# A change to a kernel

A Trainium2 kernel in Tile. Each change is traced through the code before it is run; then its result is given, and at the end why.

## The inputs

From the reference program:

~~~python
D_MODEL = 2048
BATCH = 1
SEQ = 512
DEPTH = 1
MIX_WIDTH = D_MODEL
MLA_WIDTH = D_MODEL // 2
HGRN_WIDTH = MIX_WIDTH - MLA_WIDTH
MLA_HEADS = 8
MLA_V_DIM = MLA_WIDTH // MLA_HEADS
MLA_NOPE_DIM = 128
MLA_ROPE_DIM = 64
MLA_Q_RANK = D_MODEL // 4
MLA_KV_RANK = D_MODEL // 8
ROPE_BASE = 10000.0
Q_BLOCK = 128
HGRN_HEADS = 8
HGRN_KEY_DIM = 128
HGRN_VAL_DIM = HGRN_WIDTH // HGRN_HEADS
HGRN_QK_WIDTH = HGRN_HEADS * HGRN_KEY_DIM
HGRN_CHUNK = 64
D_FF = 4 * D_MODEL
NORM_EPS = 1e-6
N_MOD = 6
IN_WIDTH = MLA_Q_RANK + MLA_KV_RANK + MLA_ROPE_DIM + 3 * HGRN_QK_WIDTH + 2 * HGRN_WIDTH
kernel_name = "hymba_mla_hgrn2_adaln_encoder_layer"
_drawn_inputs = setup_inputs
def setup_inputs(seed: int = 0) -> dict:
    key = jax.random.key(seed)
    ks = jax.random.split(key, 24)
    f32 = jnp.float32
    def nrm(k, shape, fan_in, s=1.0):
        return jax.random.normal(k, shape, f32) * (s * fan_in ** -0.5)
    def gain(k, shape):
        return 1.0 + 0.05 * jax.random.normal(k, shape, f32)
    offs = jax.random.randint(ks[2], (BATCH, 1), 0, 1024, dtype=jnp.int32)
    positions = (jnp.arange(SEQ, dtype=jnp.int32)[None, :] + offs).astype(jnp.int32)
    return {
        "x": jax.random.normal(ks[0], (BATCH, SEQ, D_MODEL), f32),
        "c": jax.random.normal(ks[1], (BATCH, D_MODEL), f32),
        "positions": positions,
        "w_mod": nrm(ks[3], (DEPTH, D_MODEL, N_MOD * D_MODEL), D_MODEL, 0.5),
        "b_mod": 0.01 * jax.random.normal(ks[4], (DEPTH, N_MOD * D_MODEL), f32),
        "pre_mix_g": gain(ks[5], (DEPTH, D_MODEL)),
        "post_mix_g": gain(ks[6], (DEPTH, D_MODEL)),
        "pre_mlp_g": gain(ks[7], (DEPTH, D_MODEL)),
        "post_mlp_g": gain(ks[8], (DEPTH, D_MODEL)),
        "w_in": nrm(ks[9], (DEPTH, D_MODEL, IN_WIDTH), D_MODEL),
        "q_norm_g": gain(ks[10], (DEPTH, MLA_Q_RANK)),
        "kv_norm_g": gain(ks[11], (DEPTH, MLA_KV_RANK)),
        "w_uq": nrm(ks[12], (DEPTH, MLA_Q_RANK, MLA_HEADS * (MLA_NOPE_DIM + MLA_ROPE_DIM)), MLA_Q_RANK),
        "w_ukv": nrm(ks[13], (DEPTH, MLA_KV_RANK, MLA_HEADS * (MLA_NOPE_DIM + MLA_V_DIM)), MLA_KV_RANK),
        "hgrn_norm_g": gain(ks[14], (DEPTH, HGRN_VAL_DIM)),
        "hgrn_lb_logits_fwd": 0.1 * jax.random.normal(ks[15], (DEPTH + 1, HGRN_QK_WIDTH), f32),
        "hgrn_lb_logits_bwd": 0.1 * jax.random.normal(ks[16], (DEPTH + 1, HGRN_QK_WIDTH), f32),
        "w_out": nrm(ks[17], (DEPTH, MIX_WIDTH, D_MODEL), MIX_WIDTH),
        "w_up": nrm(ks[18], (DEPTH, D_MODEL, D_FF), D_MODEL),
        "w_down": nrm(ks[19], (DEPTH, D_FF, D_MODEL), D_FF),
    }
def setup_inputs(seed=0):
    import zlib
    import numpy as np
    out = dict(_drawn_inputs(seed))
    spreads = {}
    factors = {'b_mod': 3.315,
     'post_mix_g': 3.703,
     'pre_mlp_g': 3.606,
     'post_mlp_g': 3.915,
     'q_norm_g': 8.0,
     'kv_norm_g': 8.0,
     'hgrn_norm_g': 17.537,
     'hgrn_lb_logits_fwd': 3.898,
     'hgrn_lb_logits_bwd': 4.306}
    for name, (base, spread) in spreads.items():
        noise = np.random.default_rng([zlib.crc32(name.encode()), seed]).standard_normal(out[name].shape)
        drawn = base * np.exp(spread * noise) if base else spread * noise
        out[name] = __import__('jax').numpy.asarray(drawn.astype(out[name].dtype))
    for name, factor in factors.items():
        out[name] = (out[name] * factor).astype(out[name].dtype)
    return out
~~~

## The kernel

This version passes the check below. Parts that the changes do not touch are left out, as marked.

~~~python
from contextlib import ExitStack
import numpy as np
import concourse.bass as bass
import concourse.tile as tile
from concourse import mybir
from concourse.masks import make_identity
from concourse._compat import with_exitstack
F32 = mybir.dt.float32
F32R = mybir.dt.float32r
I32 = mybir.dt.int32
U32 = mybir.dt.uint32
AF = mybir.ActivationFunctionType
ALU = mybir.AluOpType
AX = mybir.AxisListType
PSUM = bass.MemoryType.PSUM
DRAM = bass.MemoryType.DRAM
P = 128
S = 512
NT = S // P
D = 2048
KD = D // P
FF = 8192
HEADS = 8
EPS = 1e-6
O_Q, O_KV, O_HQ, O_FF, O_FB, O_HI, O_HG = 0, 512, 832, 1856, 2880, 3904, 4928
SM_SCALE = 192.0 ** -0.5
LEVELS = [1, 2, 4, 8, 16, 32, 64]
MAGIC = 12582912.0
PRI = 4000
def _pieces(value, n):
    out, rest = [], np.float64(value)
    for _ in range(n):
        p = np.array([rest], np.float32)
        p.view(np.uint32)[:] &= np.uint32(0xFFFFF000)
        out.append(float(p[0]))
        rest = rest - np.float64(p[0])
    return out
@with_exitstack
def encoder_layer(ctx: ExitStack, tc: tile.TileContext, a, out):
    nc = tc.nc
    def pool(name, bufs=1, **kw):
        return tc.tile_pool(name=name, bufs=bufs, reuse_waits="tile", **kw)
    def ap(t, off, dims):
        return bass.AP(t.tensor, t.offset + off, [list(t.ap[0])] + [list(d) for d in dims])
    const = ctx.enter_context(pool("const"))
    stream = ctx.enter_context(pool("stream", 3))
    small = ctx.enter_context(pool("small", 2))
    banks = {}
    def psum(n_mm, n_sd):
        if banks:
            banks["ctx"].close()
        banks["ctx"] = ExitStack()
        banks["mm"] = banks["ctx"].enter_context(pool("mm", n_mm, space=PSUM))
        banks["sd"] = banks["ctx"].enter_context(pool("sd", n_sd, space=PSUM))
# ... lines 55 to 58 left out
    w_mod, w_in, w_uq, w_ukv = a["w_mod"][0], a["w_in"][0], a["w_uq"][0], a["w_ukv"][0]
    w_out, w_up, w_down = a["w_out"][0], a["w_up"][0], a["w_down"][0]
    x2_d = dram.tile([S, D], F32, name="x2_d")
    def mmt(name):
        return banks["mm"].tile([P, 512], F32, tag="mm", name=name)
    def sdt(name):
        return banks["sd"].tile([P, 512], F32, tag="sd", name=name)
    ident = const.tile([P, P], F32, name="ident")
    make_identity(nc, ident)
    ones = const.tile([P, P], F32, name="ones")
    nc.vector.memset(ones, 1.0)
    eps = const.tile([P, 1], F32, name="eps")
    nc.vector.memset(eps, EPS)
    cols = const.tile([P, 112], F32, name="cols")
    cols2 = const.tile([P, 38], F32, name="cols2")
    cond = const.tile([P, KD], F32, name="cond")
    lbA = const.tile([P, 16], F32, name="lbA")
    lbN = const.tile([P, 16], F32, name="lbN")
    lbB = const.tile([P, 16], F32, name="lbB")
    hgb = const.tile([P, P], F32, name="hgb")
    cosT = const.tile([P, NT, 64], F32, name="cosT")
    sinT = const.tile([P, NT, 64], F32, name="sinT")
    hs = const.tile([P, KD], F32, name="hs")
    hb = const.tile([P, KD], F32, name="hb")
    hs2 = const.tile([P, KD], F32, name="hs2")
    hb2 = const.tile([P, KD], F32, name="hb2")
    def rows(v, lo, hi):
        return v[0, lo * P:hi * P].rearrange("(r p) -> r p", p=P)
    with pool("setup") as sp:
        st1 = sp.tile([112, P], F32, name="st1")
        st2 = sp.tile([38, P], F32, name="st2")
        with tc.high_priority(offset=20000):
# ... lines 91 to 100 left out
        ps = sdt("ps_st1")
        nc.tensor.transpose(ps[:, :112], st1, ident[:112, :112])
        nc.vector.tensor_copy(cols, ps[:, :112])
        ps = sdt("ps_st2")
        nc.tensor.transpose(ps[:, :38], st2, ident[:38, :38])
        nc.vector.tensor_copy(cols2, ps[:, :38])
        th = sp.tile([P, KD], F32, name="cth")
        nc.scalar.activation(th, cols[:, 0:16], AF.Tanh, scale=0.5)
        nc.vector.scalar_tensor_tensor(cond, th, 1.0, cols[:, 0:16], ALU.add, ALU.mult)
        nc.vector.tensor_scalar(cond, cond, 0.5, None, ALU.mult)
        lb = sp.tile([P, 16], F32, name="lb")
        mx = sp.tile([P, 16], F32, name="lmx")
        e0 = sp.tile([P, 16], F32, name="le0")
        e1 = sp.tile([P, 16], F32, name="le1")
        for d in range(2):
            l0 = cols2[:, 6 + 16 * d:14 + 16 * d]
            l1 = cols2[:, 14 + 16 * d:22 + 16 * d]
            o = slice(8 * d, 8 * d + 8)
            nc.vector.tensor_tensor(mx[:, o], l0, l1, ALU.max)
            nc.vector.tensor_tensor(e0[:, o], l0, mx[:, o], ALU.subtract)
            nc.vector.tensor_tensor(e1[:, o], l1, mx[:, o], ALU.subtract)
        nc.scalar.activation(e0, e0, AF.Exp)
        nc.scalar.activation(e1, e1, AF.Exp)
        nc.vector.tensor_tensor(e1, e1, e0, ALU.add)
        nc.vector.reciprocal(e1, e1)
        nc.vector.tensor_tensor(lb, e0, e1, ALU.mult)
        nc.vector.tensor_scalar(lbA, lb, -0.5, 0.5, ALU.mult, ALU.add)
        nc.vector.tensor_scalar(lbN, lb, 0.5, -0.5, ALU.mult, ALU.add)
        nc.vector.tensor_scalar(lbB, lb, 0.5, 0.5, ALU.mult, ALU.add)
        nc.vector.tensor_scalar(hgb, hgb, 0.5, None, ALU.mult)
    g_mix, g_mlp = cols[:, 16:32], cols[:, 32:48]
    b_sa, b_ca, b_sm, b_cm = cols[:, 48:64], cols[:, 64:80], cols[:, 80:96], cols[:, 96:112]
    gq, gkv = cols2[:, 0:4], cols2[:, 4:6]
    def rope_tables(sp):
        posi = sp.tile([P, NT], I32, name="posi")
        nc.scalar.dma_start(posi, a["positions"][0].rearrange("(t p) -> p t", p=P), allow_slow_non_contiguous=True)
        ifq = sp.tile([P, 32], F32, name="ifq")
        nc.scalar.dma_start(ifq, a["inv_freq"][0:1, :].partition_broadcast(P)[:, 0, :])
        posf = sp.tile([P, NT], F32, name="posf")
        nc.vector.tensor_copy(posf, posi)
        ang = sp.tile([P, NT, 32], F32, name="ang")
        nh = sp.tile([P, NT, 32], F32, name="nh")
        nl = sp.tile([P, NT, 32], F32, name="nl")
        for t in range(NT):
            nc.vector.tensor_scalar(ang[:, t, :], ifq, posf[:, t:t + 1], None, ALU.mult)
        inv2pi = float(np.float32(1.0 / (2.0 * np.pi)))
        nc.vector.tensor_scalar(nl, ang, inv2pi, MAGIC, ALU.mult, ALU.add)
        nc.vector.tensor_scalar(nl, nl, MAGIC, None, ALU.subtract)
        nc.vector.tensor_scalar(nh, nl, 1.0 / 2048.0, MAGIC, ALU.mult, ALU.add)
        nc.vector.tensor_scalar(nh, nh, MAGIC, 2048.0, ALU.subtract, ALU.mult)
        nc.vector.tensor_tensor(nl, nl, nh, ALU.subtract)
        for c in _pieces(2.0 * np.pi, 4):
            nc.vector.scalar_tensor_tensor(ang, nh, -c, ang, ALU.mult, ALU.add)
            nc.vector.scalar_tensor_tensor(ang, nl, -c, ang, ALU.mult, ALU.add)
        pi_lo = float(np.nextafter(np.float32(np.pi), np.float32(0)))
        nc.vector.tensor_scalar(ang, ang, pi_lo, -pi_lo, ALU.min, ALU.max)
        s1 = sp.tile([P, NT, 32], F32, name="s1")
        nc.scalar.activation(s1, ang, AF.Sin)
        sh = sp.tile([P, NT, 32], F32, name="shalf")
# ... lines 160 to 165 left out
    def load(pieces, nk, w, own=None):
        raw = own() if own else stream.tile([P, 1024], F32, tag="raw", name="raw", bufs=4)
        v = raw[:, :nk * w].rearrange("p (k n) -> p k n", k=nk)
        off = 0
        for src, n in pieces:
            nc.sync.dma_start(v[:, :, off:off + n], src)
            off += n
        return raw, v
    def split(raw, n):
        H = stream.tile([P, 1024], F32R, tag="wH", name="wH")
        nc.scalar.copy(H[:, :n], raw[:, :n])
        L = stream.tile([P, 1024], F32R, tag="wL", name="wL", bufs=2)
        nc.vector.tensor_tensor(L[:, :n], raw[:, :n], H[:, :n].bitcast(F32), ALU.subtract)
        return H, L
    def wslice(w, k0, nk, c0, n):
        return w[k0 * P:(k0 + nk) * P, c0:c0 + n].rearrange("(k p) n -> p k n", p=P)
    def chunk(pieces, nk, w):
        with tc.high_priority(offset=PRI):
            raw, _ = load(pieces, nk, w)
            H, L = split(raw, nk * w)
        return [t[:, :nk * w].rearrange("p (k n) -> p k n", k=nk) for t in (H, L)]
    def mm3(o, s_h, s_l, m_h, m_l, first, last):
        nc.tensor.matmul(o, s_h, m_h, start=first, stop=False)
        nc.tensor.matmul(o, s_h, m_l, start=False, stop=False)
        nc.tensor.matmul(o, s_l, m_h, start=False, stop=last)
    def hl(h_out, l_out, src):
        nc.scalar.copy(h_out, src)
        nc.vector.tensor_tensor(l_out, src, h_out.bitcast(F32), ALU.subtract)
    def rstd(r, ss, n):
        nc.scalar.activation(r, ss, AF.Sqrt, bias=eps[:, 0:1], scale=1.0 / n)
        nc.vector.reciprocal(r, r)
    def interleave(units, n):
        for _ in range(n):
            if units:
                units.pop(0)()
    def mod_block(col, fin, on_pe=False, w=512, own=None, pri=PRI):
        st = {}
        nk = 1024 // w
        def step(c):
            def run():
                with tc.high_priority(offset=pri):
                    _, v = load([(wslice(w_mod, nk * c, nk, col, w), w)], nk, w, own)
                    for k in range(nk):
                        kt = nk * c + k
                        if on_pe:
                            if kt == 0:
                                st["ps"] = sdt("modps")
                            nc.tensor.matmul(st["ps"][0:1, :w], cond[:, kt:kt + 1], v[:, k, :],
                                             start=(kt == 0), stop=(kt == KD - 1))
                        elif kt == 0:
                            st["acc"] = small.tile([P, 512], F32, tag="modacc", name="modacc")
                            nc.vector.tensor_scalar(st["acc"][:, :w], v[:, k, :], cond[:, 0:1], None, ALU.mult)
                        else:
                            nc.vector.scalar_tensor_tensor(st["acc"][:, :w], v[:, k, :], cond[:, kt:kt + 1],
                                                           st["acc"][:, :w], ALU.mult, ALU.add)
            return run
        def end():
            with tc.high_priority(offset=pri):
                if on_pe:
                    row = small.tile([P, 512], F32, tag="modacc", name="modrow")
                    nc.scalar.copy(row[0:1, :w], st["ps"][0:1, :w])
                    fin(row[0:1, :w], ones[0:1, :])
                else:
                    fin(st["acc"][:, :w], ones)
        return [step(c) for c in range(KD // nk)] + [end]
    def to_cols(dst, b):
        def fin(acc, one):
            ps = sdt("modc")
            n = dst.shape[-1]
            for j in range(n):
                nc.tensor.matmul(ps[:, j:j + 1], acc[:, j * P:(j + 1) * P], one[:, 0:1], start=True, stop=True)
            nc.vector.tensor_tensor(dst, ps[:, 0:n], b, ALU.add)
        return fin
    def to_scale(dst, b, g):
        def fin(acc, one):
            to_cols(dst, b)(acc, one)
            nc.vector.scalar_tensor_tensor(dst, dst, 1.0, g, ALU.add, ALU.mult)
        return fin
    def to_row(dst, col, gv, gcol):
        def fin(acc, one):
            bb = gp.tile([P, 512], F32, tag="modb", name="modb", bufs=1)
            nc.sync.dma_start(bb, a["b_mod"][0:1, col:col + 512].partition_broadcast(P)[:, 0, :])
            gb = gp.tile([P, 512], F32, tag="modg", name="modg", bufs=1)
            nc.sync.dma_start(gb, gv[0:1, gcol:gcol + 512].partition_broadcast(P)[:, 0, :])
            ps = sdt("modr")
            nc.tensor.matmul(ps, one, acc, start=True, stop=True)
            nc.vector.tensor_tensor(dst, ps, bb, ALU.add)
            nc.vector.tensor_tensor(dst, dst, gb, ALU.mult)
        return fin
    def blk(t, i):
        return t[:, 4 * i:4 * i + 4]
    with ExitStack() as ph:
        hp = ph.enter_context(pool("hp"))
        hH = hp.tile([P, KD, S], F32R, name="hH")
        hL = hp.tile([P, KD, S], F32R, name="hL")
        hg = ph.enter_context(pool("hg"))
        masks = hg.tile([P, len(LEVELS), P], U32, name="masks")
        nc.sync.dma_start(masks, a["masks"].rearrange("l s t -> s l t"))
        gt_t = {}
        def q_tile():
            return hg.tile([P, S], F32, tag="q", name="q", bufs=2)
        def z_tile():
            return hg.tile([P, 2, S], F32, tag="z", name="z", bufs=2)
        def v_tile():
            return hg.tile([P, NT, 256], F32, tag="v", name="v", bufs=2)
        def gate_finish(t, g):
            th = hg.tile([P, S], F32, tag="q", name="gth", bufs=2)
            nc.scalar.activation(th, g[:, t, :], AF.Tanh, scale=0.5)
            nc.vector.scalar_tensor_tensor(g[:, t, :], th, 1.0, g[:, t, :], ALU.add, ALU.mult)
            gv = g[:, t, :].rearrange("p (h e) -> p h e", h=4)
            nc.vector.tensor_tensor(gv, gv, hgb[:, None, :].broadcast_to([P, 4, P]), ALU.mult)
        def pair_pieces(kind, p, k0, nk):
            o1, o2 = (O_HQ, O_FF) if kind == "qf" else (O_FB, O_HI)
            return [(wslice(w_in, k0, nk, o1 + 256 * p, 256), 256), (wslice(w_in, k0, nk, o2 + 256 * p, 256), 256)]
        def group_pieces(gid, k0, nk):
            kind, p = gid
            if kind == "hg":
                return [(wslice(w_in, k0, nk, O_HG + 512 * p, 512), 512)], 512
            if kind == "ql":
                return [(wslice(w_in, k0, nk, O_Q, 512), 512)], 512
            if kind == "kv":
                return [(wslice(w_in, k0, nk, O_KV, 320), 320)], 320
            return pair_pieces(kind, p, k0, nk), 512
        def bank_mms(gid, n, o, kt, H, L, k, first, last):
            kind = gid[0]
            if kind in ("hg", "ql", "kv"):
                w = 320 if kind == "kv" else 512
                ts_ = slice(n * P, (n + 1) * P)
                mm3(o[:, :w], hH[:, kt, ts_], hL[:, kt, ts_], H[:, k, :], L[:, k, :], first, last)
            elif kind == "qf" or n < 2:
                ns = slice(n * P, (n + 1) * P)
                mm3(o, H[:, k, ns], L[:, k, ns], hH[:, kt, :], hL[:, kt, :], first, last)
            else:
                for t in (2 * n - 4, 2 * n - 3):
                    ts_ = slice(t * P, (t + 1) * P)
                    ov = o[:, (t % 2) * 256:(t % 2) * 256 + 256]
                    mm3(ov, hH[:, kt, ts_], hL[:, kt, ts_], H[:, k, 256:512], L[:, k, 256:512],
                        first and t % 2 == 0, last and t % 2 == 1)
        def group_mms(gid, pss, kt, H, L, k, first, last):
            for n in range(4):
                bank_mms(gid, n, pss[n], kt, H, L, k, first, last)
        def run_block(gid, k0, k1, units, per):
            pss = [mmt(f"g{gid[0]}{gid[1]}_{n}") for n in range(4)]
            for kt in range(k0, k1, 2):
                pcs, w = group_pieces(gid, kt, 2)
                H, L = chunk(pcs, 2, w)
                interleave(units, per)
                for n in range(4):
                    for k in range(2):
                        bank_mms(gid, n, pss[n], kt + k, H, L, k, kt + k == k0, kt + k == k1 - 1)
            return pss
        def start_block(gid, k0, k1, units, per, tiles):
            hl_ = []
            for kt in range(k0, k1, 2):
                pcs, w = group_pieces(gid, kt, 2)
                hl_.append(chunk(pcs, 2, w))
                interleave(units, per)
            for n, d in enumerate(acc_dst(gid, tiles)):
                ps = mmt(f"s{gid[0]}_{n}")
                for kt in range(k0, k1):
                    H, L = hl_[(kt - k0) // 2]
                    bank_mms(gid, n, ps, kt, H, L, kt % 2, kt == k0, kt == k1 - 1)
                with tc.high_priority(offset=PRI):
                    if k0 == 0:
                        nc.scalar.copy(d, ps)
                    else:
                        nc.vector.tensor_tensor(d, d, ps, ALU.add)
        def acc_dst(gid, tiles):
            kind = gid[0]
            if kind == "hg":
                return [tiles[gid][:, t, :] for t in range(NT)]
            if kind == "qf":
                q0, q1, z0, z1 = tiles[gid]
                return [q0, q1, z0[:, 0, :], z1[:, 0, :]]
            z0, z1, v = tiles[gid]
            return [z0[:, 1, :], z1[:, 1, :], v[:, 0:2, :].rearrange("p a b -> p (a b)"),
                    v[:, 2:4, :].rearrange("p a b -> p (a b)")]
        def evac_direct(gid, pss, tiles):
            d = acc_dst(gid, tiles)
            ctx_ = tc.high_priority(offset=PRI)
            ctx_.__enter__()
            for n in range(4):
                if gid[0] == "qf" and n >= 2 or gid[0] == "bi" and n < 2:
                    nc.scalar.activation(d[n], pss[n], AF.Tanh, scale=0.5)
                else:
                    nc.scalar.copy(d[n], pss[n])
            ctx_.__exit__(None, None, None)
        def hgrn_head(hd, q, z, v, j, gate):
            w = wk
            KR = w.tile([P, 2, S], F32, tag="KR", name="KR")
            QP = w.tile([P, 2, S], F32, tag="QP", name="QP")
            A = w.tile([P, NT, S], F32, tag="A", name="A")
# ... lines 358 to 362 left out
            M = w.tile([P, S], F32, tag="M", name="M", bufs=2)
# ... lines 364 to 371 left out
            for h in LEVELS + [128, 256]:
                if h < 128:
                    M = w.tile([P, S], F32, tag="M", name="M", bufs=2)
# ... lines 375 to 415 left out
                if h < 128:
                    odd = LEVELS.index(h) % 2
                    T2 = w.tile([P, 3, np_], F32, tag=f"T{2 + odd}", name="T2")
# ... lines 419 to 425 left out
                    T = T2
# ... lines 427 to 432 left out
            r_t = w.tile([P, S], F32, tag="M", name="rt", bufs=2).rearrange("p (t e) -> p t e", t=NT)
            ss = small.tile([P, NT], F32, tag="ss", name="ss")
# ... lines 435 to 443 left out
            hl(recH[:, :, hd, :], recL[:, :, hd, :], ps.rearrange("p (t s) -> p t s", t=NT))
        def hgrn_pair(p, tiles, raw):
            q0, q1, z0, z1 = tiles[("qf", p)]
            v = tiles[("bi", p)][2]
            for j, (q, z) in enumerate(((q0, z0), (q1, z1))):
                if raw:
                    nc.scalar.activation(z, z, AF.Tanh, scale=0.5)
                hgrn_head(2 * p + j, q, z, v, j, gt_t[p // 2])
        def pair_tiles(kind, p, tiles):
            if kind == "qf":
                tiles[("qf", p)] = [q_tile(), q_tile(), z_tile(), z_tile()]
            else:
                tiles[("bi", p)] = tiles[("qf", p)][2:] + [v_tile()]
        tiles = {}
        with pool("start", side="right") as stp:
            xn = stp.tile([P, NT, D], F32, name="xn")
            ss = small.tile([P, NT], F32, tag="ssl", name="ssx")
            with tc.high_priority(offset=15000):
                for t in range(NT):
                    nc.sync.dma_start(xn[:, t, :], x_d[t * P:(t + 1) * P, :])
            def mraw():
                return stp.tile([P, 1024], F32, tag="mraw", name="mraw", bufs=5)
            bounds = [0, 2, 4, 8, 12, 16]
            mod = []
            for i in range(5):
                k0, k1 = bounds[i], bounds[i + 1]
                w = (k1 - k0) * P
                mod.append(mod_block(P * k0, to_cols(hb[:, k0:k1], b_sa[:, k0:k1]), False, w, mraw)
                           + mod_block(2048 + P * k0, to_scale(hs[:, k0:k1], b_ca[:, k0:k1], g_mix[:, k0:k1]),
                                       False, w, mraw))
            for u in mod[0]:
                u()
            for t in range(NT):
# ... lines 477 to 481 left out
            g0 = hg.tile([P, NT, 512], F32, tag="gate", name="gate", bufs=2)
            gt_t[0] = g0
            tiles[("hg", 0)] = g0
            pair_tiles("qf", 0, tiles)
            pair_tiles("bi", 0, tiles)
            g1 = hg.tile([P, NT, 512], F32, tag="gate", name="gate", bufs=2)
            gt_t[1] = g1
            order = [("hg", 0), ("qf", 0), ("bi", 0)]
            res = [banks["mm"].tile([P, 512], F32, tag="res", name=f"res{t}", bufs=4) for t in range(NT)]
            for i in range(5):
                k0, k1 = bounds[i], bounds[i + 1]
                for kt in range(k0, k1):
                    ps = sdt("xT")
                    for t in range(NT):
                        nc.tensor.transpose(ps[:, t * P:(t + 1) * P], xn[:, t, kt * P:(kt + 1) * P], ident)
                    hv = stp.tile([P, S], F32, tag="hv", name="hv", bufs=2)
                    nc.scalar.activation(hv, ps, AF.Identity, scale=hs[:, kt:kt + 1], bias=hb[:, kt:kt + 1])
                    hl(hH[:, kt, :], hL[:, kt, :], hv)
                nxt = mod[i + 1] if i < 4 else []
                for gid in order:
                    start_block(gid, k0, k1, nxt, 3, tiles)
                for kt in range(k0, k1, 2):
                    pcs, w = group_pieces(("hg", 1), kt, 2)
                    H, L = chunk(pcs, 2, w)
                    interleave(nxt, 2)
                    for k in range(2):
                        group_mms(("hg", 1), res, kt + k, H, L, k, kt + k == 0, kt + k == KD - 1)
                interleave(nxt, len(nxt))
            for t in range(NT):
                nc.scalar.copy(g1[:, t, :], res[t])
            for t in range(NT):
                gate_finish(t, g0)
                gate_finish(t, g1)
        psum(5, 3)
        with pool("trig", side="right") as tp:
            rope_tables(tp)
        recp = ctx.enter_context(pool("recp", side="right"))
        recH = recp.tile([P, NT, 8, P], F32R, name="recH")
        recL = recp.tile([P, NT, 8, P], F32R, name="recL")
        wk_ctx = ExitStack()
        wk = wk_ctx.enter_context(pool("wk", side="right"))
        units = []
        for i in range(4):
            units += mod_block(3 * 2048 + 512 * i, to_cols(blk(hb2, i), blk(b_sm, i)))
            units += mod_block(4 * 2048 + 512 * i, to_scale(blk(hs2, i), blk(b_cm, i), blk(g_mlp, i)))
        hgrn_pair(0, tiles, True)
        for p in range(1, 4):
            for kind in ("qf", "bi"):
                gid = (kind, p)
                pss = run_block(gid, 0, KD, units, 1)
                pair_tiles(kind, p, tiles)
                evac_direct(gid, pss, tiles)
            hgrn_pair(p, tiles, False)
        wk_ctx.close()
        fr_ctx = ExitStack()
        front = fr_ctx.enter_context(pool("front", side="right"))
        kvH = front.tile([P, 2, S], F32R, name="kvH")
        kvL = front.tile([P, 2, S], F32R, name="kvL")
        qlH = front.tile([P, 4, S], F32R, name="qlH")
        qlL = front.tile([P, 4, S], F32R, name="qlL")
        krr = small.tile([P, NT, 64], F32, tag="krr", name="krr", bufs=1)
        for gid, w, dH, dL, gain in ((("kv", 0), 256, kvH, kvL, gkv), (("ql", 0), 512, qlH, qlL, gq)):
            pss = run_block(gid, 0, KD, units, 1)
            if w == 256:
                t4 = v_tile()
                dst = [t4[:, t, :] for t in range(NT)]
            else:
                t2 = [z_tile(), z_tile()]
                dst = [t2[t // 2][:, t % 2, :] for t in range(NT)]
            ss = small.tile([P, NT], F32, tag="ssl", name="ssl")
            hi = tc.high_priority(offset=PRI)
            hi.__enter__()
            for t in range(NT):
                nc.scalar.activation(dst[t], pss[t][:, :w], AF.Square, accum_out=ss[:, t:t + 1])
                if w == 256:
                    nc.vector.tensor_copy(krr[:, t, :], pss[t][:, 256:320])
            rstd(ss, ss, w)
            for t in range(NT):
                nc.vector.tensor_scalar(dst[t], pss[t][:, :w], ss[:, t:t + 1], None, ALU.mult)
            hi.__exit__(None, None, None)
            for kt in range(w // P):
                ps = sdt("latT")
                for t in range(NT):
                    nc.tensor.transpose(ps[:, t * P:(t + 1) * P], dst[t][:, kt * P:(kt + 1) * P], ident)
                nc.scalar.activation(dH[:, kt, :], ps, AF.Copy, scale=gain[:, kt:kt + 1])
                nc.vector.scalar_tensor_tensor(dL[:, kt, :], ps, gain[:, kt:kt + 1], dH[:, kt, :].bitcast(F32),
                                               ALU.mult, ALU.subtract)
    attp = ctx.enter_context(pool("attp"))
    atH = attp.tile([P, NT, 8, P], F32R, name="atH")
    atL = attp.tile([P, NT, 8, P], F32R, name="atL")
    with ExitStack() as ph:
        rop = ph.enter_context(pool("rop"))
        QS = rop.tile([P, HEADS, S], F32R, name="QS")
        KS = rop.tile([P, S], F32R, name="KS")
        KX = rop.tile([P, S], F32R, name="KX")
        def rotate(dst, src, t, n, tmp):
            c = cosT[:, t, :][:, None, :].broadcast_to([P, n, 64])
            nc.vector.tensor_tensor(dst, src, c, ALU.mult)
            for o in (0, 32):
                s_ = sinT[:, t, o:o + 32][:, None, :].broadcast_to([P, n, 32])
                nc.vector.tensor_tensor(tmp[:, :, o:o + 32], src[:, :, 32 - o:64 - o], s_, ALU.mult)
            nc.vector.tensor_tensor(dst, dst, tmp, ALU.add)
        with pool("rtmp", 2) as rt:
            ps = sdt("krT")
            for t in range(NT):
                rk = rt.tile([P, 2, 64], F32, tag="rk", name="rk")
                tmp = rt.tile([P, 1, 64], F32, tag="rkt", name="rkt")
                rotate(rk[:, 0:1, :], krr[:, t:t + 1, :], t, 1, tmp)
                nc.vector.tensor_copy(rk[:, 1, :], rk[:, 0, :])
                nc.tensor.transpose(ps[:, t * P:(t + 1) * P], rk.rearrange("p a b -> p (a b)"), ident)
            hl(KS, KX, ps)
            pss = [mmt(f"qr{t}") for t in range(NT)]
            for k0 in range(0, 4, 2):
                src = w_uq[k0 * P:(k0 + 2) * P, :].rearrange("(k p) (h c) -> p k h c", p=P, c=192)
                with tc.high_priority(offset=PRI):
                    raw = stream.tile([P, 1024], F32, tag="raw", name="raw", bufs=4)
# ... lines 598 to 600 left out
                    H, L = split(raw, 1024)
# ... lines 602 to 607 left out
            for t in range(NT):
                rq = rt.tile([P, HEADS, 2, 64], F32, tag="rq", name="rq")
                tmp = rt.tile([P, HEADS, 64], F32, tag="rqt", name="rqt")
# ... lines 611 to 623 left out
        def weights(pp):
            with tc.high_priority(offset=PRI):
                raw = stream.tile([P, 1024], F32, tag="raw", name="raw", bufs=4)
                rv = raw.rearrange("p (k h c) -> p k h c", k=4, h=2)
                src = w_uq.rearrange("(k p) (h c) -> p k h c", p=P, c=192)
                for j in range(2):
                    nc.sync.dma_start(rv[:, :, j, :], src[:, :, 2 * pp + j, 0:P])
                qw = [t.rearrange("p (k h c) -> p k h c", k=4, h=2) for t in split(raw, 1024)]
            kw = [t.rearrange("p k (h b c) -> p k h b c", h=2, b=2)
                  for t in chunk([(wslice(w_ukv, 0, 2, 512 * pp, 512), 512)], 2, 512)]
            wts[pp] = qw + kw
        def project(hd):
# ... lines 636 to 642 left out
            qH = hd_p.tile([P, S], F32R, tag="qH", name="qH")
            qL = hd_p.tile([P, S], F32R, tag="qL", name="qL")
# ... lines 645 to 648 left out
            kH = hd_p.tile([P, S], F32R, tag="kH", name="kH")
            kL = hd_p.tile([P, S], F32R, tag="kL", name="kL")
            hl(kH, kL, ps)
            qk[hd] = (qH, qL, kH, kL)
            if j == 0:
                vH = hd_p.tile([P, NT, 256], F32R, tag="vH", name="vH")
                vL = hd_p.tile([P, NT, 256], F32R, tag="vL", name="vL")
# ... lines 656 to 666 left out
        def scores(hd, t):
# ... lines 668 to 673 left out
            st = small.tile([P, 4], F32, tag="sm", name="sm", bufs=4)
            nc.vector.reduce_max(st[:, 0:1], ps, axis=AX.X)
            nc.vector.tensor_scalar(st[:, 1:2], st[:, 0:1], -SM_SCALE, None, ALU.mult)
            pe = hd_p.tile([P, S], F32, tag="pe", name="pe")
# ... lines 678 to 681 left out
        def flip(hd, t):
            if t == 0:
                pt_t[hd] = (hd_p.tile([P, NT, S], F32R, tag="pH", name="pH", bufs=1),
                            hd_p.tile([P, NT, S], F32R, tag="pL", name="pL", bufs=1))
            pH, pL = pt_t[hd]
            pe = pe_t.pop((hd, t))
            pt = mmt("pT")
            for k in range(NT):
                nc.tensor.transpose(pt[:, k * P:(k + 1) * P], pe[:, k * P:(k + 1) * P], ident)
            ts_ = slice(t * P, (t + 1) * P)
            hl(pH[:, :, ts_], pL[:, :, ts_], pt.rearrange("p (k s) -> p k s", k=NT))
        def weigh(hd):
            pp, j = hd // 2, hd % 2
            vH, vL = vv[pp]
            pH, pL = pt_t.pop(hd)
            ps = mmt("av")
            for k in range(NT):
                mm3(ps, vH[:, k, j * P:(j + 1) * P], vL[:, k, j * P:(j + 1) * P], pH[:, k, :], pL[:, k, :],
                    k == 0, k == NT - 1)
            hl(atH[:, :, hd, :], atL[:, :, hd, :], ps.rearrange("p (t s) -> p t s", t=NT))
# ... lines 702 to 722 left out
    def cat(kt):
        return (atH, atL, kt) if kt < 8 else (recH, recL, kt - 8)
    gp = ctx.enter_context(pool("gp"))
    G = gp.tile([P, D], F32, name="G")
    with ExitStack() as ph:
        wo = ph.enter_context(pool("wo"))
        GA = wo.tile([P, D], F32, name="GA")
        mix = wo.tile([P, NT, D], F32, name="mix")
        ssm = small.tile([P, NT, 4], F32, tag="ssm", name="ssm", bufs=1)
        late, units = units, []
        for i in range(4):
            units += mod_block(2 * 2048 + 512 * i, to_row(GA[:, 512 * i:512 * i + 512], 2 * 2048 + 512 * i,
                                                         a["post_mix_g"], 512 * i))
        units += late
        kts = list(range(8, 16)) + list(range(8))
        def project_out(c, toks, per):
            pss = {t: mmt(f"wo{t}") for t in toks}
            for i in range(0, KD, 2):
                H, L = chunk([(wslice(w_out, kts[i], 2, 512 * c, 512), 512)], 2, 512)
                interleave(units, per)
                for t in toks:
                    for k in range(2):
                        cH, cL, kk = cat(kts[i] + k)
                        mm3(pss[t], cH[:, t, kk, :], cL[:, t, kk, :], H[:, k, :], L[:, k, :],
                            i + k == 0, i + k == KD - 1)
            cs = slice(512 * c, 512 * c + 512)
            for t in toks:
                jk = wo.tile([P, S], F32, tag="jk", name="jk", bufs=1)
                nc.scalar.activation(jk, pss[t], AF.Square, accum_out=ssm[:, t, c:c + 1])
                nc.vector.tensor_tensor(mix[:, t, cs], pss[t], GA[:, cs], ALU.mult)
        def residual(t):
            xr = wo.tile([P, D], F32, tag="xr", name="xr", bufs=2)
            nc.sync.dma_start(xr, x_d[t * P:(t + 1) * P, :])
            m = mix[:, t, :]
            r = small.tile([P, 2], F32, tag="r2", name="r2")
            nc.vector.reduce_sum(r[:, 0:1], ssm[:, t, :], axis=AX.X)
            rstd(r[:, 0:1], r[:, 0:1], D)
            nc.vector.scalar_tensor_tensor(m, m, r[:, 0:1], xr, ALU.mult, ALU.add)
            nc.sync.dma_start(x2_d[t * P:(t + 1) * P, :], m)
            nc.scalar.activation(xr, m, AF.Square, accum_out=r[:, 1:2])
            rstd(r[:, 1:2], r[:, 1:2], D)
            nc.vector.tensor_scalar(xr, m, r[:, 1:2], None, ALU.mult)
            for g in range(4):
                ps = sdt("x2T")
                for k in range(4):
                    nc.tensor.transpose(ps[:, k * P:(k + 1) * P], xr[:, (4 * g + k) * P:(4 * g + k + 1) * P], ident)
                hv = wo.tile([P, S], F32, tag="hv2", name="hv2", bufs=2)
                for k in range(4):
                    kt = 4 * g + k
                    ks = slice(k * P, (k + 1) * P)
                    if k % 2:
                        nc.scalar.activation(hv[:, ks], ps[:, ks], AF.Identity, scale=hs2[:, kt:kt + 1],
                                             bias=hb2[:, kt:kt + 1])
                    else:
                        nc.vector.tensor_scalar(hv[:, ks], ps[:, ks], hs2[:, kt:kt + 1], hb2[:, kt:kt + 1],
                                                ALU.mult, ALU.add)
                cH, cL, kk = cat(4 * g)
                hl(cH[:, t, kk:kk + 4, :], cL[:, t, kk:kk + 4, :], hv.rearrange("p (k s) -> p k s", k=4))
        for c in range(3):
            project_out(c, range(NT), 2)
        for t0 in (0, 2):
            project_out(3, (t0, t0 + 1), 2)
            for t in (t0, t0 + 1):
                residual(t)
    with ExitStack() as ph:
        ml = ph.enter_context(pool("ml"))
        y = ml.tile([P, NT, D], F32, name="y")
        units = []
        for i in range(4):
            units += mod_block(5 * 2048 + 512 * i, to_row(G[:, 512 * i:512 * i + 512], 5 * 2048 + 512 * i,
                                                         a["post_mlp_g"], 512 * i))
        NG = FF // 512
        def up(g, halves=((0, 4),)):
            pss = [mmt(f"up{n}") for n in range(4)]
            for t0, t1 in halves:
                for k0 in range(0, KD, 2):
                    H, L = chunk([(wslice(w_up, k0, 2, 512 * g, 512), 512)], 2, 512)
                    interleave(units, 1 if g > 1 else 0)
                    for n in range(4):
                        ns = slice(n * P, (n + 1) * P)
                        o = pss[n][:, t0 * P:t1 * P]
                        for k in range(2):
                            cH, cL, kk = cat(k0 + k)
                            mm3(o, H[:, k, ns], L[:, k, ns], cH[:, t0:t1, kk, :], cL[:, t0:t1, kk, :],
                                k0 + k == 0, k0 + k == KD - 1)
            uH = ml.tile([P, 4, S], F32R, tag="uH", name="uH", bufs=2)
            uL = ml.tile([P, 4, S], F32R, tag="uL", name="uL", bufs=2)
            for n in range(4):
                r = ml.tile([P, S], F32, tag="relu", name="relu", bufs=2)
                nc.scalar.activation(r, pss[n], AF.Relu)
                nc.vector.tensor_tensor(r, r, r, ALU.mult)
                hl(uH[:, n, :], uL[:, n, :], r)
            return uH, uL
        def down(g, u):
            uH, uL = u
            for c in range(4):
                pss = [mmt(f"dn{t}") for t in range(NT)]
                for k0 in range(0, 4, 2):
                    H, L = chunk([(wslice(w_down, 4 * g + k0, 2, 512 * c, 512), 512)], 2, 512)
# ... lines 822 to 832 left out
        def down_last(g, u):
            uH, uL = u
            held = []
            for i in range(8):
                c, k0 = i // 2, 2 * (i % 2)
                with tc.high_priority(offset=PRI):
# ... lines 839 to 841 left out
                    H = ap(dH, o, [[1, 1024]])
                    L = ap(dL, o, [[1, 1024]])
                    hl(H, L, raw)
                held.append((ap(dH, o, [[512, 2], [1, 512]]), ap(dL, o, [[512, 2], [1, 512]])))
            for t in range(NT):
                ts_ = slice(t * P, (t + 1) * P)
                xr = ml.tile([P, D], F32, tag="x2r", name="x2r")
                nc.sync.dma_start(xr, x2_d[t * P:(t + 1) * P, :])
                r = small.tile([P, 6], F32, tag="r6", name="r6")
                for c in range(4):
                    cs = slice(512 * c, 512 * c + 512)
                    ps = mmt(f"dl{t}")
                    for k in range(4):
                        H, L = held[2 * c + k // 2]
# ... lines 856 to 858 left out
                    jk = ml.tile([P, S], F32, tag="relu", name="yjk", bufs=2)
# ... lines 860 to 873 left out
_INS = ["x", "c", "positions", "w_mod", "b_mod", "pre_mix_g", "post_mix_g", "pre_mlp_g", "post_mlp_g", "w_in",
        "q_norm_g", "kv_norm_g", "w_uq", "w_ukv", "hgrn_norm_g", "hgrn_lb_logits_fwd", "hgrn_lb_logits_bwd",
        "w_out", "w_up", "w_down"]
def _constants():
    s = np.arange(P)[:, None]
    t = np.arange(P)[None, :]
    masks = np.stack([((s // h) ^ 1) == (t // h) for h in LEVELS]).astype(np.uint32)
    inv_freq = (10000.0 ** (-np.arange(32) / 32.0)).astype(np.float32)
    return {"masks": masks, "inv_freq": inv_freq[None, :]}
def build(nc, shapes):
    aps = {n: nc.dram_tensor(f"in_{n}_dram", s, mybir.dt.from_np(np.dtype(d)), kind="ExternalInput").ap()
           for n, (s, d) in shapes.items()}
    out = nc.dram_tensor("out_0_dram", (1, S, D), F32, kind="ExternalOutput").ap()
    with tile.TileContext(nc) as tc:
        encoder_layer(tc, aps, out[0])
def kernel(**inputs):
    import concourse.bacc as bacc
    from concourse.bass_utils import run_bass_kernel_spmd
    arrays = {n: np.ascontiguousarray(inputs[n]) for n in _INS}
    arrays.update(_constants())
    nc = bacc.Bacc("TRN2", target_bir_lowering=False, num_devices=1)
    build(nc, {n: (v.shape, v.dtype) for n, v in arrays.items()})
    r = run_bass_kernel_spmd(nc, [{f"in_{n}_dram": v for n, v in arrays.items()}], core_ids=[0])
    return r.results[0]["out_0_dram"]
~~~

## The check

Each version is built for the chip and then run in the instruction-level simulator with its race detector on. The run must end, and the outputs must be finite and agree with the reference within bounds. A version can fail by a data race, a semaphore race, a deadlock, NaN or inf, wrong values, a read of memory that it has not written, or a refusal by the build. The simulator fills memory that was never written with NaN and refuses most reads of bytes that still belong to an earlier tile. Tile gives a tile its slot at its first write; tiles of one tag take their slots in the order in which the code first writes them, while other ready work may be reordered; a deadlock over slots is found when the kernel is built.

## Change 1, to the kernel above

~~~diff
--- before.py
+++ after.py
@@ -127,7 +127,6 @@
         nc.vector.tensor_scalar(lbA, lb, -0.5, 0.5, ALU.mult, ALU.add)
         nc.vector.tensor_scalar(lbN, lb, 0.5, -0.5, ALU.mult, ALU.add)
         nc.vector.tensor_scalar(lbB, lb, 0.5, 0.5, ALU.mult, ALU.add)
-        nc.vector.tensor_scalar(hgb, hgb, 0.5, None, ALU.mult)
     g_mix, g_mlp = cols[:, 16:32], cols[:, 32:48]
     b_sa, b_ca, b_sm, b_cm = cols[:, 48:64], cols[:, 64:80], cols[:, 80:96], cols[:, 96:112]
     gq, gkv = cols2[:, 0:4], cols2[:, 4:6]
@@ -198,59 +197,49 @@
         for _ in range(n):
             if units:
                 units.pop(0)()
-    def mod_block(col, fin, on_pe=False, w=512, own=None, pri=PRI):
+    def mod_block(spans, fin, own=None):
         st = {}
+        w = sum(n for _, n in spans)
         nk = 1024 // w
         def step(c):
             def run():
-                with tc.high_priority(offset=pri):
-                    _, v = load([(wslice(w_mod, nk * c, nk, col, w), w)], nk, w, own)
+                with tc.high_priority(offset=PRI):
+                    _, v = load([(wslice(w_mod, nk * c, nk, col, n), n) for col, n in spans], nk, w, own)
                     for k in range(nk):
                         kt = nk * c + k
-                        if on_pe:
-                            if kt == 0:
-                                st["ps"] = sdt("modps")
-                            nc.tensor.matmul(st["ps"][0:1, :w], cond[:, kt:kt + 1], v[:, k, :],
-                                             start=(kt == 0), stop=(kt == KD - 1))
-                        elif kt == 0:
-                            st["acc"] = small.tile([P, 512], F32, tag="modacc", name="modacc")
+                        if kt == 0:
+                            st["acc"] = small.tile([P, 1024], F32, tag="modacc", name="modacc", bufs=1)
                             nc.vector.tensor_scalar(st["acc"][:, :w], v[:, k, :], cond[:, 0:1], None, ALU.mult)
                         else:
                             nc.vector.scalar_tensor_tensor(st["acc"][:, :w], v[:, k, :], cond[:, kt:kt + 1],
                                                            st["acc"][:, :w], ALU.mult, ALU.add)
             return run
         def end():
-            with tc.high_priority(offset=pri):
-                if on_pe:
-                    row = small.tile([P, 512], F32, tag="modacc", name="modrow")
-                    nc.scalar.copy(row[0:1, :w], st["ps"][0:1, :w])
-                    fin(row[0:1, :w], ones[0:1, :])
-                else:
-                    fin(st["acc"][:, :w], ones)
+            with tc.high_priority(offset=PRI):
+                fin(st["acc"])
         return [step(c) for c in range(KD // nk)] + [end]
-    def to_cols(dst, b):
-        def fin(acc, one):
+    def to_cols(h_b, h_s, b_b, b_s, g):
+        def fin(acc):
             ps = sdt("modc")
-            n = dst.shape[-1]
-            for j in range(n):
-                nc.tensor.matmul(ps[:, j:j + 1], acc[:, j * P:(j + 1) * P], one[:, 0:1], start=True, stop=True)
-            nc.vector.tensor_tensor(dst, ps[:, 0:n], b, ALU.add)
-        return fin
-    def to_scale(dst, b, g):
-        def fin(acc, one):
-            to_cols(dst, b)(acc, one)
-            nc.vector.scalar_tensor_tensor(dst, dst, 1.0, g, ALU.add, ALU.mult)
+            n = h_b.shape[-1]
+            for j in range(2 * n):
+                nc.tensor.matmul(ps[:, j:j + 1], acc[:, j * P:(j + 1) * P], ones[:, 0:1], start=True, stop=True)
+            nc.vector.tensor_tensor(h_b, ps[:, 0:n], b_b, ALU.add)
+            nc.vector.tensor_tensor(h_s, ps[:, n:2 * n], b_s, ALU.add)
+            nc.vector.scalar_tensor_tensor(h_s, h_s, 1.0, g, ALU.add, ALU.mult)
         return fin
     def to_row(dst, col, gv, gcol):
-        def fin(acc, one):
-            bb = gp.tile([P, 512], F32, tag="modb", name="modb", bufs=1)
-            nc.sync.dma_start(bb, a["b_mod"][0:1, col:col + 512].partition_broadcast(P)[:, 0, :])
-            gb = gp.tile([P, 512], F32, tag="modg", name="modg", bufs=1)
-            nc.sync.dma_start(gb, gv[0:1, gcol:gcol + 512].partition_broadcast(P)[:, 0, :])
-            ps = sdt("modr")
-            nc.tensor.matmul(ps, one, acc, start=True, stop=True)
-            nc.vector.tensor_tensor(dst, ps, bb, ALU.add)
-            nc.vector.tensor_tensor(dst, dst, gb, ALU.mult)
+        def fin(acc):
+            for o in (0, 512):
+                bb = gp.tile([P, 512], F32, tag="modb", name="modb", bufs=1)
+                nc.sync.dma_start(bb, a["b_mod"][0:1, col + o:col + o + 512].partition_broadcast(P)[:, 0, :])
+                gb = gp.tile([P, 512], F32, tag="modg", name="modg", bufs=1)
+                nc.sync.dma_start(gb, gv[0:1, gcol + o:gcol + o + 512].partition_broadcast(P)[:, 0, :])
+                ps = sdt("modr")
+                nc.tensor.matmul(ps, ones, acc[:, o:o + 512], start=True, stop=True)
+                d = dst[:, o:o + 512]
+                nc.vector.tensor_tensor(d, ps, bb, ALU.add)
+                nc.vector.tensor_tensor(d, d, gb, ALU.mult)
         return fin
     def blk(t, i):
         return t[:, 4 * i:4 * i + 4]
@@ -271,9 +260,10 @@
         def gate_finish(t, g):
             th = hg.tile([P, S], F32, tag="q", name="gth", bufs=2)
             nc.scalar.activation(th, g[:, t, :], AF.Tanh, scale=0.5)
-            nc.vector.scalar_tensor_tensor(g[:, t, :], th, 1.0, g[:, t, :], ALU.add, ALU.mult)
+            nc.gpsimd.tensor_scalar(th, th, 0.5, 0.5, ALU.mult, ALU.add)
+            nc.gpsimd.tensor_tensor(g[:, t, :], g[:, t, :], th, ALU.mult)
             gv = g[:, t, :].rearrange("p (h e) -> p h e", h=4)
-            nc.vector.tensor_tensor(gv, gv, hgb[:, None, :].broadcast_to([P, 4, P]), ALU.mult)
+            nc.gpsimd.tensor_tensor(gv, gv, hgb[:, None, :].broadcast_to([P, 4, P]), ALU.mult)
         def pair_pieces(kind, p, k0, nk):
             o1, o2 = (O_HQ, O_FF) if kind == "qf" else (O_FB, O_HI)
             return [(wslice(w_in, k0, nk, o1 + 256 * p, 256), 256), (wslice(w_in, k0, nk, o2 + 256 * p, 256), 256)]
@@ -468,9 +458,9 @@
             for i in range(5):
                 k0, k1 = bounds[i], bounds[i + 1]
                 w = (k1 - k0) * P
-                mod.append(mod_block(P * k0, to_cols(hb[:, k0:k1], b_sa[:, k0:k1]), False, w, mraw)
-                           + mod_block(2048 + P * k0, to_scale(hs[:, k0:k1], b_ca[:, k0:k1], g_mix[:, k0:k1]),
-                                       False, w, mraw))
+                ks = slice(k0, k1)
+                mod.append(mod_block([(P * k0, w), (2048 + P * k0, w)],
+                                     to_cols(hb[:, ks], hs[:, ks], b_sa[:, ks], b_ca[:, ks], g_mix[:, ks]), mraw))
             for u in mod[0]:
                 u()
             for t in range(NT):
@@ -499,7 +489,7 @@
                     hl(hH[:, kt, :], hL[:, kt, :], hv)
                 nxt = mod[i + 1] if i < 4 else []
                 for gid in order:
-                    start_block(gid, k0, k1, nxt, 3, tiles)
+                    start_block(gid, k0, k1, nxt, 2, tiles)
                 for kt in range(k0, k1, 2):
                     pcs, w = group_pieces(("hg", 1), kt, 2)
                     H, L = chunk(pcs, 2, w)
@@ -522,8 +512,8 @@
         wk = wk_ctx.enter_context(pool("wk", side="right"))
         units = []
         for i in range(4):
-            units += mod_block(3 * 2048 + 512 * i, to_cols(blk(hb2, i), blk(b_sm, i)))
-            units += mod_block(4 * 2048 + 512 * i, to_scale(blk(hs2, i), blk(b_cm, i), blk(g_mlp, i)))
+            units += mod_block([(3 * 2048 + 512 * i, 512), (4 * 2048 + 512 * i, 512)],
+                               to_cols(blk(hb2, i), blk(hs2, i), blk(b_sm, i), blk(b_cm, i), blk(g_mlp, i)))
         hgrn_pair(0, tiles, True)
         for p in range(1, 4):
             for kind in ("qf", "bi"):
@@ -566,6 +556,7 @@
                 nc.scalar.activation(dH[:, kt, :], ps, AF.Copy, scale=gain[:, kt:kt + 1])
                 nc.vector.scalar_tensor_tensor(dL[:, kt, :], ps, gain[:, kt:kt + 1], dH[:, kt, :].bitcast(F32),
                                                ALU.mult, ALU.subtract)
+        interleave(units, len(units))
     attp = ctx.enter_context(pool("attp"))
     atH = attp.tile([P, NT, 8, P], F32R, name="atH")
     atL = attp.tile([P, NT, 8, P], F32R, name="atL")
@@ -729,11 +720,10 @@
         GA = wo.tile([P, D], F32, name="GA")
         mix = wo.tile([P, NT, D], F32, name="mix")
         ssm = small.tile([P, NT, 4], F32, tag="ssm", name="ssm", bufs=1)
-        late, units = units, []
-        for i in range(4):
-            units += mod_block(2 * 2048 + 512 * i, to_row(GA[:, 512 * i:512 * i + 512], 2 * 2048 + 512 * i,
-                                                         a["post_mix_g"], 512 * i))
-        units += late
+        units = []
+        for i in range(2):
+            c = 2 * 2048 + 1024 * i
+            units += mod_block([(c, 1024)], to_row(GA[:, 1024 * i:1024 * i + 1024], c, a["post_mix_g"], 1024 * i))
         kts = list(range(8, 16)) + list(range(8))
         def project_out(c, toks, per):
             pss = {t: mmt(f"wo{t}") for t in toks}
@@ -779,7 +769,7 @@
                 cH, cL, kk = cat(4 * g)
                 hl(cH[:, t, kk:kk + 4, :], cL[:, t, kk:kk + 4, :], hv.rearrange("p (k s) -> p k s", k=4))
         for c in range(3):
-            project_out(c, range(NT), 2)
+            project_out(c, range(NT), 3)
         for t0 in (0, 2):
             project_out(3, (t0, t0 + 1), 2)
             for t in (t0, t0 + 1):
@@ -788,9 +778,9 @@
         ml = ph.enter_context(pool("ml"))
         y = ml.tile([P, NT, D], F32, name="y")
         units = []
-        for i in range(4):
-            units += mod_block(5 * 2048 + 512 * i, to_row(G[:, 512 * i:512 * i + 512], 5 * 2048 + 512 * i,
-                                                         a["post_mlp_g"], 512 * i))
+        for i in range(2):
+            c = 5 * 2048 + 1024 * i
+            units += mod_block([(c, 1024)], to_row(G[:, 1024 * i:1024 * i + 1024], c, a["post_mlp_g"], 1024 * i))
         NG = FF // 512
         def up(g, halves=((0, 4),)):
             pss = [mmt(f"up{n}") for n in range(4)]
~~~

### Trace

1. Hunks in the diff's order.
 - Setup: the halving of `hgb` goes.
 - `mod_block`: takes `spans`, sums them to `w`, loses the PE path and `pri`. The `modacc` tile becomes [P, 1024] with `bufs=1`. `end` passes the whole tile.
 - `to_cols`: now makes shift and scale from one `modc` bank; `to_scale` goes.
 - `to_row`: loops over two 512 halves.
 - `gate_finish`: three elementwise instructions on `nc.gpsimd`.
 - Start phase: one joint block per bound, `per` 3 to 2.
 - `hb2`/`hs2` units are joint, and drained after the latent loop.
 - Output phase: `late` goes, two 1024-wide GA blocks, `per` 2 to 3.
 - MLP: two 1024-wide G blocks.

2. Gate arithmetic. Before, the gate was (th+1)·g·(hgb/2). Now th becomes 0.5·th+0.5, g is multiplied by it, and then by the full `hgb`. The products agree apart from rounding. `hgb` is a const tile whose load is in left-out lines. The removed line read and wrote it in place, so its bytes are written in setup before this use. Whether another left-out line reads `hgb` cannot be seen; every printed use is covered.

3. Is GpSimd legal here? `th`, `g` and `hgb` come from `hg` and `const`, both SBUF pools, so the PSUM prohibition is not met. All are F32 on 128 partitions. The gate's [P, 4, 128] view with a broadcast of `hgb` keeps the partition in dim 0. The Trainium skill warns that consecutive Pool instructions are no barrier between Q7 cores. Here each instruction reads in a partition only what was written in that partition, and the tile dependencies cover the ScalarE tanh, the three GpSimd instructions among themselves and the later readers. The port shared with VectorE blocks the loser for a time; it changes no value. This closes.

4. Does `gth` close a cycle of slots? Tag `q` has two slots, held by q0 and q1 from `start_block` until head work reads them. `gate_finish` comes before `hgrn_pair(0)` in the code, so `gth` must wait until a q tile is released by a later instruction. If q0's last read needed the finished gate, this would be a cycle. The q reads are in left-out lines of `hgrn_head`, and the change alters neither the allocation nor the tanh that first writes `gth`. It moves only consumers to another engine. These consumers need `th`, `g` and `hgb`, all from earlier work, so no new edge leads back to q0's release. Whether left-out head lines issue on GpSimd cannot be seen; ready work may be reordered there too. No new cycle follows from the printed lines.

5. Shapes in the start phase. Bounds are 0, 2, 4, 8, 12, 16.
 - i=0: two spans of 256, w=512, nk=2, 8 steps plus `end`. `load` fills v[:, 0:2, 0:256] and [256:512], that is all 1024 columns of `mraw`.
 - i=2 and i=4: two spans of 512, w=1024, nk=1, 16 steps plus `end`.
 At kt=0 VectorE writes acc[:, :w]; kt=1 to 15 accumulate into the same range. At i=0 columns 512 to 1023 of acc are unwritten. Are they read? `to_cols` has n=2 and reads j=0..3, columns 0 to 511. At n=4 it reads j=0..7, columns 0 to 1023. Nothing unwritten is read.

6. `modc` contents: columns 0..n-1 come from the shift span, n..2n-1 from the scale span, matching the order (P·k0, 2048+P·k0). VectorE adds `b_b` to the first, `b_s` to the second, then forms (h_s+1)·g. Each matmul has `start=True` in one bank. The Trainium skill says that this clears bits, not data, over the bank. Every column is a complete single-matmul group, so no later accumulation is harmed. Each VectorE instruction has at most one PSUM input.

7. Are `hb`/`hs` finished before use? mod[0] runs wholly before the loop. For each i, `interleave(nxt, len(nxt))` ends mod[i+1] before the next bound's transposes. The first trip with one kt pair takes 3·2+2=8 of 9 units; the drain takes the ninth. With i=1, 8 of 17 run and the drain takes the rest. The fill is complete for every bound.

8. `modacc` with one slot: can blocks overlap? Units are popped in list order: all steps, `end`, then the next block. The next first write depends on the last matmul of the earlier `end`, which needs an `sd` bank. Earlier `sd` holders (`xT`, `latT`, `modc`) are freed by readers earlier in the code. The `raw` tiles are also first written in code order. Each wait points to earlier work, so a chain of waits cannot return on itself. Size: two times 2 KiB before, one times 4 KiB now; no growth per partition.

9. `hb2`/`hs2`: four blocks of 17 units make 68. `run_block` is called six times in the pairs and twice for the latents, 8 units each, 64 in all. Four remain, and `interleave(units, len(units))` runs them while `hp`, `small` and the psum pools are open. Dropping `late` therefore loses nothing, and `residual` reads finished scales. A left-out attention line using `units` would find an empty list, which `interleave` accepts.

10. GA: 34 units. `project_out(0)` runs 24 before its `GA[:, 0:512]` read; unit 17 finished columns 0 to 1023. `project_out(1)` pops the last 10 over its first four trips, so `GA[:, 1024:2048]` is written before c=2 reads it. In `to_row`, `acc[:, 0:512]` and [512:1024] with `ones` sum over partitions into full banks, and `bb`/`gb` offsets advance by o in both b_mod and the gain. The `modb` and `modg` single slots wait for the preceding half's adds and multiplies, earlier in order.

11. G: 34 units, one per `up` trip for g>1. The calls of `up` are in left-out lines. With 8 trips per call, g=2..6 are enough out of 16 groups, and the 36 units of before needed the same five. Reads of G lie in `down_last`, partly left out.

12. Names: no printed caller still uses `on_pe`, `pri`, `to_scale` or the two-argument `fin`. `mraw` is now the third argument, `own`. Outer `c` and `ks` are shadowed by locals in `project_out`, `step` and `residual`.

13. Weighing. No fault stands. The riskiest new access is `modacc` on its single slot, closed by the in-order `units.pop(0)()` with `end` before the next block. Next is the early reading of GA, closed by 24 units popped against 17 needed. The residual doubt is left-out uses of `hgb` and slot behaviour around `gth`. The forecast is a pass.

Verdict before the run: it passes the check (chance of passing: 88 in 100).

### Result

The version passed the check.

## Why change 1 passed

A near version deadlocked:

~~~text
DeadlockException: Deadlock detected!
Tile modacc_7288 (needed by I-7289, InstTensorScalarPtr from kernel.py::212) is waiting for a slot of tag 'modacc' (without tag= or offset=, a tile's tag is its name) of pool 'small' (bufs=1); all of that tag's slots are held by modacc_5369.
Tile raw_7353 (needed by I-7354, InstDMACopy from kernel.py::170) is waiting for a slot of tag 'raw' (without tag= or offset=, a tile's tag is its name) of pool 'stream' (bufs=4); all of that tag's slots are held by raw_7286, raw_7290, raw_7323, raw_7326.
[cut]
~~~

From that version to this one:

~~~diff
--- before.py
+++ after.py
@@ -557,4 +557,5 @@
                 nc.vector.scalar_tensor_tensor(dL[:, kt, :], ps, gain[:, kt:kt + 1], dH[:, kt, :].bitcast(F32),
                                                ALU.mult, ALU.subtract)
+        interleave(units, len(units))
     attp = ctx.enter_context(pool("attp"))
     atH = attp.tile([P, NT, 8, P], F32R, name="atH")
@@ -720,9 +721,8 @@
         mix = wo.tile([P, NT, D], F32, name="mix")
         ssm = small.tile([P, NT, 4], F32, tag="ssm", name="ssm", bufs=1)
-        late, units = units, []
+        units = []
         for i in range(2):
             c = 2 * 2048 + 1024 * i
             units += mod_block([(c, 1024)], to_row(GA[:, 1024 * i:1024 * i + 1024], c, a["post_mix_g"], 1024 * i))
-        units += late
         kts = list(range(8, 16)) + list(range(8))
         def project_out(c, toks, per):
@@ -770,5 +770,5 @@
                 hl(cH[:, t, kk:kk + 4, :], cL[:, t, kk:kk + 4, :], hv.rearrange("p (k s) -> p k s", k=4))
         for c in range(3):
-            project_out(c, range(NT), 2)
+            project_out(c, range(NT), 3)
         for t0 in (0, 2):
             project_out(3, (t0, t0 + 1), 2)
~~~

The place most likely to break is `modacc`, cut by the change to one slot with `bufs=1`. The joint `hb2`/`hs2` list has 4·17 = 68 units. Eight `run_block` calls of 8 trips pop 64, so the fourth block stops after 13 steps: its accumulator holds the only slot, with three steps and `end` still to come.

The near version built the GA units first and then ran `units += late`. Its first GA step needs a `modacc` slot, while the release lies in `late`, later in the code. The message fits: `modacc_7288` waits and `modacc_5369` holds the slot; by the printed lines the fourth block's accumulator is the only one left open at that point. `raw_7353` waits on four held `raw` tiles, likely loads queued behind the stuck step. The rule stands under "The check": tiles of one tag are first written in code order. The message shows the effect.

`interleave(units, len(units))` runs the four leftovers, `end` included, before GA units exist. The original kernel survived because `small` gave the tag two slots: 72 units, 64 popped, one accumulator held, one slot free for GA.

`project_out(c, range(NT), 3)` closes a second risk. With 2, c=0 pops 16 of the 17 units that precede its GA read; with 3 it pops 24. That fault of the near version was not run.

The trace in hindsight. The forecast was right. Step 9 decided it: 68 units, 64 popped, four drained. Step 8 argued from pop order inside one list and did not ask what a half-finished block does to the next list; step 13 repeated that reason, so the drain's role as release of the single slot stayed unsaid. Step 10's 24 against 17 is right and closes the second risk. Steps 2, 4, 9 and 11 touched left-out lines and marked them so. The pass settles, for the build and the simulator, the doubts about other uses of `hgb` and about slots for `gth`; it settles nothing about a chip.

To carry over. When a change cuts an accumulator tag to one slot, count the units left in each interleaved list at the point where the next list starts, and check that the open block's `end` comes before the next block's first write.
